# A change to a kernel

A Trainium2 kernel in raw Bass. Each change is traced through the code before it is run; then its result is given, and at the end why.

## The inputs

From the reference program:

~~~python
D_MODEL = 1024
BATCH = 1
SEQ = 512
DEPTH = 1
HEAD_DIM = 64
NSA_HEADS = 8
NSA_KV_HEADS = 2
NSA_REP = NSA_HEADS // NSA_KV_HEADS
CMP_LEN = 32
CMP_STRIDE = 16
CMP_HIDDEN = 256
SLC_LEN = 64
SLC_COUNT = 16
WINDOW = 512
DSA_HEADS = 8
KV_LATENT = 128
IDX_HEADS = 8
IDX_DIM = 64
IDX_TOPK_MAX = 256
N_HEADS_TOTAL = NSA_HEADS + DSA_HEADS
MIX_WIDTH = N_HEADS_TOTAL * HEAD_DIM
N_BUCKETS = 32
BUCKET_EXACT = 16
BUCKET_MAX_DIST = 128
N_EXPERTS = 32
TOP_K = 4
D_EXPERT = D_MODEL
SWIGLU_LIMIT = 7.0
SWIGLU_ALPHA = 1.702
MOE_BLOCK = 128
Q_BLOCK = 128
SLC_Q_BLOCK = 32
FORCE_SCORE = 1e4
LN_EPS = 1e-5
RMS_EPS = 1e-6
DEEPNORM_ALPHA = (2 * DEPTH) ** 0.25
DEEPNORM_BETA = (8 * DEPTH) ** -0.25
IN_COLS = sum(IN_SPLITS)
kernel_name = 'hybrid_nsa_dsa_moe_deepnorm_block'
~~~

The reference program's inputs, by name, type and shape:

~~~text
x: float32 [1, 512, 1024]
c: float32 [1, 1024]
w_ada: float32 [1, 1024, 6144]
b_ada: float32 [1, 6144]
w_in: float32 [1, 1024, 2528]
cmp_k_pos: float32 [1, 32, 64]
cmp_k_w1: float32 [1, 2048, 256]
cmp_k_w2: float32 [1, 256, 64]
cmp_v_pos: float32 [1, 32, 64]
cmp_v_w1: float32 [1, 2048, 256]
cmp_v_w2: float32 [1, 256, 64]
ckv_gain: float32 [1, 128]
kidx_gain: float32 [1, 64]
kidx_bias: float32 [1, 64]
w_uk: float32 [1, 8, 128, 64]
w_uv: float32 [1, 8, 128, 64]
nsa_out_gain: float32 [1, 512]
dsa_out_gain: float32 [1, 512]
rel_bias: float32 [32, 16]
w_out: float32 [1, 1024, 1024]
ln1_gain: float32 [1, 1024]
ln1_bias: float32 [1, 1024]
w_router: float32 [1, 1024, 32]
b_router: float32 [1, 32]
w_gate: float32 [1, 32, 1024, 1024]
b_gate: float32 [1, 32, 1024]
w_up: float32 [1, 32, 1024, 1024]
b_up: float32 [1, 32, 1024]
w_down: float32 [1, 32, 1024, 1024]
b_down: float32 [1, 32, 1024]
ln2_gain: float32 [1, 1024]
ln2_bias: float32 [1, 1024]
~~~

## The kernel

This version passes the check below. Parts that the changes do not touch are left out, as marked.

~~~python
import math
from contextlib import ExitStack
import concourse.bass as bass
import numpy as np
from concourse import mybir
T = 512
D = 1024
P = 128
QT = T // P
KC = D // P
DH = 64
NH = 8
NG = 2
# ... lines 14 to 18 left out
NE = 32
TOPK_EXP = 4
# ... lines 21 to 42 left out
NOWHERE = 4096
C_ID, C_TRI, C_IOTA, C_CMASK, C_CAUS, C_TV, C_W = 0, 128, 256, 384, 512, 640, 644
M_J, M_IOTA, M_TIE, M_THR, M_K, M_PAR, M_E, M_W = 0, 1, 33, 66, 82, 210, 338, 339
FIRST_A, FIRST_B = 0, 1
def build_layer(nc, a, out):
    f32, bf16, i32, u32 = mybir.dt.float32, mybir.dt.bfloat16, mybir.dt.int32, mybir.dt.uint32
    ALU, ACT, AX = mybir.AluOpType, mybir.ActivationFunctionType, mybir.AxisListType
    ds = bass.ds
    ctx = ExitStack()
    with ctx:
        def sb(name, shape, dt=f32):
            return ctx.enter_context(nc.sbuf_tensor(name, shape, dt))
        def sem(name):
            return ctx.enter_context(nc.semaphore(name))
# ... lines 57 to 61 left out
        ringf = ring[:, :, :].rearrange("p a b -> p (a b)")
        hTf = hT[:, :, :].rearrange("p a b -> p (a b)")
        w_in = ringf[:, 0:KC * IN_COLS].rearrange("p (k n) -> p k n", k=KC)
        ada1 = att[:, :].rearrange("p (k n) -> p k n", k=KC)
        def part(first, *shape):
# ... lines 67 to 69 left out
            v = att[:, first:first + n]
# ... lines 71 to 89 left out
        X = pa[:, 2048:4096].rearrange("p (s g t) -> p s g t", s=2, g=NG)
        PT = ringf[:, 16384:19456].rearrange("p (u h n) -> p u h n", u=3, h=2)
# ... lines 92 to 101 left out
        cst = sb("cst", [P, C_W])
        ident = cst[:, C_ID:C_ID + P]
# ... lines 104 to 106 left out
        cbias = sb("cbias", [P, NKK, NH])
# ... lines 108 to 127 left out
        w2 = ringf[:, 20224:20480].rearrange("p (s f d) -> p s f d", s=2, f=2)
        wukv = ringf[:, 20480:21504].rearrange("p (s h d) -> p s h d", s=2, h=NH)
        sel_s = ringf[:, 21504:23040].rearrange("p (q t) -> p q t", q=3)
        E_sb = ringf[0:16, 21504:21504 + EW]
        selm = ringf[:, 23040:23808].bitcast(bf16).rearrange("p (q t) -> p q t", q=3)
        ada_bias = ringf[:, 20480:21504].rearrange("p (u n) -> p u n", u=4)
        rst, msq, rtmp = small[:, 580:584], small[:, 584:588], small[:, 588:592]
        ones = ringf[:, 24096:24224]
        cone = ringf[:, 24320:24576].bitcast(bf16)
        banks = ctx.enter_context(nc.psum_tensor("banks", [P, 8, 512], f32))
        bank = [banks[:, n, :] for n in range(8)]
# ... lines 139 to 141 left out
        w_out = ringf[:, 8192:16384].rearrange("p (k n) -> p k n", k=KC)
        ada_ring = [ringf[:, n * 4096:(n + 1) * 4096].rearrange("p (k n) -> p k n", k=KC) for n in range(4)]
# ... lines 144 to 148 left out
        yt = ringf[:, 16384:18432].rearrange("p (u n) -> p u n", u=2)
        h2 = ringf[:, 18432:20480].rearrange("p (u n) -> p u n", u=2)
        h2T = ringf[:, 20480:21504].rearrange("p (k t) -> p k t", k=KC)
        ada_part = ringf[:, 22016:22784].rearrange("p (u n) -> p u n", u=3)
        w_rt = ringf[:, 23808:24064].rearrange("p (k e) -> p k e", k=KC)
        b_rt = ringf[:, 24064:24096]
        ms = master[:, :, :].rearrange("p a b -> p (a b)")
        cb = cbias[:, :, :].rearrange("p a b -> p (a b)")
        TG = cb[:, 0:198].bitcast(bf16).rearrange("p (q e n) -> p q e n", q=QT, n=3)
        posr = cb[:, 200:332].rearrange("p (q n) -> p q n", q=QT)
        moe_cst = cb[:, 332:365]
        iota4 = moe_cst[:, M_IOTA:M_IOTA + GT].unsqueeze(1).to_broadcast([P, 4, GT])
        TGk = cb[:, 365:377].bitcast(bf16).rearrange("p (q n) -> p q n", q=QT)
        base_i, ends_i, done7_i = cb[:, 377:409].bitcast(i32), cb[:, 445:448].bitcast(i32), cb[:, 413:445].bitcast(i32)
        slot_tok, backv, warm = cb[:, 409:410], cb[:, 410:411], cb[:, 411:412]
        perm_i, done_i = identb[:, 0:64].bitcast(i32), identb[:, 64:128].bitcast(i32)
        land_i = ms[:, 0:NX + 2].bitcast(i32)
        G2 = cst[:, 256:512]
        item_i = cst[:, 512:512 + NXL].bitcast(i32)
        lnst = misc[:, 768:816].rearrange("p (q n) -> p q n", q=QT)
        lnmv = misc[:, 816:824].rearrange("p (q n) -> p q n", q=QT)
        lnr = misc[:, 824:832].rearrange("p (n q) -> p n q", q=QT)
        val = misc[:, 832:840].rearrange("p (n v) -> p n v", v=2)
# ... lines 172 to 177 stand in the diff
        tc = ringf[0:NE, 22272:22272 + M_W - M_TIE]
        tie, thr = tc[:, 0:33], tc[:, M_THR - M_TIE:M_THR - M_TIE + 16]
        kth, parity = tc[:, M_K - M_TIE:M_K - M_TIE + NX], tc[:, M_PAR - M_TIE:M_PAR - M_TIE + NX]
        ecol = tc[:, M_E - M_TIE:M_E - M_TIE + 1]
        steps = ringf[0:NE, 22592:23120].rearrange("p (e k) -> p e k", k=16)
        n33, key = ringf[0:NE, 23120:23153], ringf[0:NE, 23160:23193]
        tA, tB, tC = (ringf[0:NE, 23200 + 32 * n:23232 + 32 * n] for n in range(3))
        ccol = [ringf[0:NE, 23296 + n:23297 + n] for n in range(24)]
        WP = ringf[0:NE, 23328:23408].bitcast(bf16)
        diagG = ringf[0:NE, 23408:23424].bitcast(bf16)
        colsb = ringf[0:NE, 23424:23426].bitcast(bf16)
        Wf = ringf[0:NE, 23440:23568]
        trib = identb
        gcl = cst[:, 0:256]
        sig, ucl = (bank[n][:, 0:256] for n in (5, 6))
        yb, xg = (misc[:, 256 * n:256 * n + 256] for n in range(2))
        hTe = misc[:, 512:768].rearrange("p (k t) -> p k t", k=KC)
# ... lines 195 to 201 left out
        acc = ringf[:, 0:4096].rearrange("p (q n) -> p q n", q=QT)
        ft = ringf[:, 4096:8192].rearrange("p (q n) -> p q n", q=QT)
# ... lines 204 to 211 left out
        def loaded(name):
            if name not in loads:
                loads[name] = sem("ld_" + name)
            return loads[name]
# ... lines 216 to 251 left out
        s_O, s_oev, s_sq = sem("pair_done"), sem("pair_in_sbuf"), sem("squares_ready")
        s_ss, s_rt, s_mix = sem("squares_summed"), sem("inverse_roots_ready"), sem("mix_ready")
# ... lines 254 to 256 left out
        s_cS, s_cSub, s_cExp, s_cN = sem("cmp_logits"), sem("cmp_shifted"), sem("cmp_exp"), sem("cmp_probs")
        s_cT, s_cTev = sem("cmp_T"), sem("cmp_T_in_sbuf")
        s_hTa, s_gsig, s_tab, s_idb = sem("hT_ready_act"), sem("gates_ready"), sem("table_row_ready"), sem("square_bf16_ready")
        s_quart, s_qev = sem("ada_quarters_done"), sem("ada_quarters_in_sbuf")
# ... lines 261 to 267 stand in the diff
        s_free, s_open = sem("ring_part_free"), sem("expert_banks_open")
        s_wg = [sem(f"gate_up{k}_loaded") for k in range(KC)]
        s_wd = [sem(f"down{q}_loaded") for q in range(4)]
        s_bg, s_bd = sem("gate_up_bias_loaded"), sem("down_bias_loaded")
# ... lines 272 to 294 left out
        def half_of(h):
            return slice(h * DH, (h + 1) * DH)
# ... lines 297 to 308 left out
        def _(sp):
            def load(name, dst, src):
                sp.dma_start(dst, src).then_inc(loaded(name), 16)
            def row_load(n, src):
                dst = rows[n] if n < 5 else arena[:, 19 + n, :]
                load("rows", dst, src.to_broadcast([P, D]))
# ... lines 315 to 317 left out
            load("cst", cst[:, :], a["k_cst"])
# ... lines 319 to 330 left out
            with nc.allow_non_contiguous_dma(reason="small vectors with features on partitions"):
# ... lines 332 to 334 left out
                for half in range(2):
                    hs = slice(half * DH, (half + 1) * DH)
# ... lines 337 to 347 left out
            sp.wait_ge(loaded("tab"), 48)
# ... lines 349 to 363 left out
            for s, src in enumerate((kcT, vcT)):
                for g in range(NG):
                    for lp in range(2):
                        sp.dma_start(X[lp * DH:(lp + 1) * DH, s, g, 0:T - 1],
# ... lines 368 to 375 left out
            for n, c in enumerate((2, 4, 3, 5)):
                for j in range(4):
                    c0 = c * D + 256 * j
                    load("ada_bias", ada_bias[32 * j:32 * j + 32, n, :], a["b_ada"][:, c0:c0 + 256].to_broadcast([32, 256]))
            sp.wait_ge(s_sel, 3)
            load("w_rt", w_rt, a["w_router"][0].rearrange("(k p) n -> p k n", p=P))
            load("w_rt", b_rt, a["b_router"].to_broadcast([P, NE]))
# ... lines 383 to 391 left out
            def row_of(first, n):
                return first + n if type(first) is int else ds(first + n, 1)
            def gate_up_load(k, e, first, m):
                dst = arena[:, row_of(first, 2 * k + m), :]
                if type(first) is not int:
                    dst = dst.rearrange("p a n -> p (a n)")
                src = a["w_up" if m else "w_gate"][0, e].rearrange("a (p k) n -> k p (a n)", k=KC)[k]
                sp.dma_start(dst, src).then_inc(s_wg[k], 16)
            def down_load(q, e, first):
                rows2 = slice(first + 16 + 2 * q, first + 18 + 2 * q) if type(first) is int else ds(first + (16 + 2 * q), 2)
# ... lines 402 to 408 left out
            eA, eB = slice(FIRST_A, FIRST_A + 1), slice(FIRST_B, FIRST_B + 1)
            sp.wait_ge(s_quart, 4)
            for k in range(4):
                for m in range(2):
                    gate_up_load(k, eA, 0, m)
# ... lines 414 to 423 left out
            sp.wait_ge(loaded("ada_d"), 16)
# ... lines 425 to 434 left out
            sp.wait_ge(loaded("b_exp"), 48)
            def second(k):
                if k < 4:
                    sp.wait_ge(s_wg[k], 32)
                for m in range(2):
                    gate_up_load(k, eB, 24, m)
            for k in (2, 4, 5, 6, 7):
                second(k)
            def rows_out(q):
                sp.wait_ge(s_h2, q + 1)
                sp.dma_start(h2_rows[q * P:(q + 1) * P, :], h2[:, q % 2, :]).then_inc(s_h2st[q % 2], 16)
                sp.wait_ge(s_x1, q + 1)
# ... lines 447 to 469 stand in the diff
                sp.wait_ge(s_h2st[n], 32)
            sp.wait_ge(s_rT, QT)
            for q in (0, 1):
                down_load(q, eA, 0)
            sp.wait_ge(s_tables, 1)
            for q in (2, 3):
                down_load(q, eA, 0)
# ... lines 477 to 481 left out
            with sp.Fori(2, NE) as x:
# ... lines 483 to 486 left out
                first = b * 24
# ... lines 488 to 490 left out
                for k in range(KC):
                    if k == KC - 1:
# ... lines 493 to 495 left out
                    sp.wait_ge(s_wg[k], x * 32)
                    for m in range(2):
                        gate_up_load(k, e, first, m)
# ... lines 499 to 501 left out
                for q in range(4):
# ... lines 503 to 507 left out
                    down_load(q, e, first)
# ... lines 509 to 519 left out
        def _(pool):
            pool.wait_ge(loaded("cst"), 16)
            nc.gpsimd.memset(cone, 1.0)
            nc.gpsimd.memset(ones, 1.0)
            nc.gpsimd.tensor_copy(identb[:, :], ident).then_inc(s_idb, 1)
            pool.wait_ge(s_X, 16 * 8)
            pool.wait_ge(loaded("small"), 16 * 14)
            nc.gpsimd.memset(blk_pads, 0.0).then_inc(s_blk, 1)
            for s in range(2):
                for g in range(NG):
                    base = X[:, s, g, :]
                    for lh in range(2):
                        v = base[:, 16 * lh:16 * lh + 496].rearrange("p (c l m) -> p l c m", l=8, m=2)[:, :, :, 0]
                        nc.gpsimd.tensor_tensor(
                            blk[s][:, 2 * lh:2 * lh + 2, :, CP * g:CP * g + NCMP], v.rearrange("p (a b) c -> p a b c", b=4),
                            pos2[:, s, 8 * lh:8 * lh + 8].rearrange("p (a b) -> p a b", b=4).unsqueeze(3).to_broadcast([P, 2, 4, NCMP]),
                            ALU.add).then_inc(s_blk, 1)
            own = [0]
            def link(ins):
                own[0] += 1
                ins.then_inc(chain_s["pool"], 1)
                pool.wait_ge(chain_s["pool"], own[0])
            def squares(p):
                pool.wait_ge(s_oev, p + 1)
                n, first = p // 4, p % 4 == 0
                own_sq = sqs[n] if first else sq[:, 2 * n + 1, :]
                if first:
# ... lines 547 to 549 left out
                if p == NH - 1:
# ... lines 551 to 554 left out
            pool.wait_ge(s_cTev, 2)
            for p in range(NH - 1):
                squares(p)
            pool.wait_ge(s_S, 2 * NS)
            nc.gpsimd.tensor_copy(trib[:, :], cst[:, C_TRI:C_TRI + P]).then_inc(s_idb, 1)
# ... lines 560 to 565 stand in the diff
            nc.gpsimd.tensor_scalar(ln1g, ln1g, ALPHA, None, ALU.mult)
            nc.gpsimd.tensor_scalar(ln1b, ln1b, ALPHA, None, ALU.mult).then_inc(s_ab, 1)
            for q in range(QT):
                pool.wait_ge(s_xh, q + 1)
                pool.wait_ge(s_ab, 1)
# ... lines 571 to 614 left out
        def _(pe):
            pe.wait_ge(loaded("tab"), 32)
# ... lines 617 to 620 left out
            for n in range(17):
                last = nc.tensor.matmul(bank[7][:, n * NH:(n + 1) * NH], onehot[:, 384 + 16 * n:384 + 16 * n + P], tab[0:33, 0:NH],
                                        start=True, stop=True)
            last.then_inc(s_cb, 1)
            pe.wait_ge(loaded("x"), 16)
            pe.wait_ge(loaded("cst"), 16)
            def x_transposes(k):
                for q in range(QT):
                    last = nc.tensor.transpose(XB[k][:, q * P:(q + 1) * P],
                                               xn[:, q, k * P:(k + 1) * P], ident)
# ... lines 631 to 638 left out
            for k in range(KC):
                if k % 2 == 0:
                    pe.wait_ge(loaded(f"ada{k // 2}"), 16)
                for c in range(4):
                    last = nc.tensor.matmul(bank[7][32 * c:32 * c + 32, :], siluc[:, k:k + 1].to_broadcast([P, 32]),
                                            ada1[:, k, c * 512:(c + 1) * 512], start=(k == 0), stop=(k == KC - 1))
            last.then_inc(s_quart, 1)
            pe.wait_ge(s_qev, 1)
            for j in range(4):
                last = nc.tensor.transpose(bank[7][:, j * P:(j + 1) * P], ada_rows1[:, j * P:(j + 1) * P], ident)
# ... lines 649 to 659 left out
            def after_projection(i):
                if i == 6:
                    pe.wait_ge(s_nat, 1)
                    for q in range(QT):
                        nc.tensor.transpose(bank[4][:, q * P:(q + 1) * P], nat[:, q, N_CKV:N_CKV + P], ident)
                        last = nc.tensor.transpose(bank[5][:, q * P:(q + 1) * P], kin[:, q, :], ident)
# ... lines 666 to 680 left out
                if i == 14:
# ... lines 682 to 684 left out
                    pe.wait_ge(loaded("w1"), 64)
# ... lines 686 to 708 left out
                if i == 19:
                    pe.wait_ge(s_gTev, 1)
                    pe.wait_ge(s_kvev, 8)
                    pe.wait_ge(loaded("small"), 16 * 14)
# ... lines 713 to 722 left out
            for i, (tr, where, _dst) in enumerate(proj):
                if i in (0, 4, 8, 12, 16):
                    pe.wait_ge(loaded(f"w_in{i // 4}"), 16 * sum(w_in_part(m[1]) == i // 4 for m in W_IN_MOVES))
# ... lines 726 to 745 left out
            def quarters_part(i, m):
                if m == 0:
                    pe.wait_ge(loaded(f"ada{i}"), 48)
# ... lines 749 to 770 left out
            def roots_spread(n):
                pe.wait_ge(s_rt, n + 1)
                for q in range(QT):
                    last = nc.tensor.matmul(bank[4 if n else 7][:, q * P:(q + 1) * P], rst[:, q:q + 1].to_broadcast([P, P]), ident,
                                            start=True, stop=True)
                last.then_inc(s_rb, 1)
            def mixed(q, n, k0, k1):
                for k in range(k0, k1):
                    pe.wait_ge(s_mix, k + 1 if k >= 4 else 4)
                    last = nc.tensor.matmul(YB[q][n][:, :], mixT[:, k, q * P:(q + 1) * P], w_out[:, k, n * 512:(n + 1) * 512],
                                            start=(k == 0), stop=(k == KC - 1))
                if k1 == KC:
                    last.then_inc(s_y, 1)
            def beside(s):
                if s in (6, 8):
                    g = (s - 6) // 2
                    pe.wait_ge(s_cN, g + 1)
                    for q in range(QT):
                        last = nc.tensor.transpose(bank[7 - g][:, q * P:(q + 1) * P], Pc[g][:, q * P:(q + 1) * P], ident)
# ... lines 790 to 794 left out
                if s == 48:
                    pe.wait_ge(loaded("w_out"), 48)
                    mixed(0, 0, 0, 3)
# ... lines 798 to 821 left out
            def transposes(s):
# ... lines 823 to 826 left out
                for half in range(2):
                    for kb in range(q + 1):
                        last = nc.tensor.transpose(bank[3 + half][:, kb * P:(kb + 1) * P], Sb[:, s % 4, half, kb * P:(kb + 1) * P], ident)
                last.then_inc(s_T, 1)
            def outputs(s):
# ... lines 832 to 836 left out
                if begins and p >= 2:
                    pe.wait_ge(s_oev, p - 1)
# ... lines 839 to 848 left out
                if p < 4 and s == last_step(p):
                    pe.wait_ge(s_cTev, 2)
                    rows32 = slice(CP * p, CP * p + CP)
# ... lines 852 to 864 left out
            mixed(0, 1, 0, 2)
            sum_of_squares(1)
            mixed(0, 0, 3, 4)
            mixed(0, 1, 2, 4)
            mixed(1, 0, 0, 1)
            roots_spread(1)
            mixed(1, 0, 1, 4)
            for n in range(2):
                mixed(0, n, 4, KC)
# ... lines 874 to 907 stand in the diff
                    nc.tensor.matmul(bank[5][:, q * NE:(q + 1) * NE], trib[:, :] if q2 == q else cone[:, 0:P], selb[:, q2, :],
                                     start=(q2 == 0), stop=(q2 == q))
            for q in range(QT):
                nc.tensor.matmul(bank[6][0:NE, 0:NE], cone[:, 0:NE], selb[:, q, :], start=(q == 0), stop=(q == QT - 1))
            for q in range(QT):
                last = nc.tensor.matmul(bank[6][0:NE, NE:NE + 1], selb[:, q, :], cone[:, 0:1], start=(q == 0), stop=(q == QT - 1))
# ... lines 914 to 916 left out
            last.then_inc(s_open, 1)
            def slots():
                for q in range(QT):
                    last = nc.tensor.matmul(bank[4][:, 0:6], OH[:, q, :], TGk[:, q, :], start=(q == 0), stop=(q == QT - 1))
# ... lines 921 to 927 stand in the diff
            nc.tensor.matmul(bank[6][0:1, 384:416], colsb[:, 2:3], WP[:, NX:NX + NE], start=True, stop=True)
            nc.tensor.matmul(bank[6][0:1, 416:448], colsb[:, 3:4], WP[:, NX:NX + NE], start=True, stop=True).then_inc(s_pos, 1)
            def strip(j):
                return slice(GT * j, GT * j + GT)
            def quarter(j):
                return slice(256 * j, 256 * j + 256)
            def two(v):
                return v.rearrange("p (m n) -> p m n", m=2)
            def gate_up(b, k, landed):
                pe.wait_ge(s_wg[k], landed)
                for j in range(4):
                    last = nc.tensor.matmul(two(bank[2 * b][strip(j), :]), hTe[:, k, :],
                                            arena[:, 24 * b + 2 * k:24 * b + 2 * k + 2, quarter(j)],
                                            start=False, stop=(k == KC - 1), skip_group_check=True)
                last.then_inc(s_a if k == KC - 1 else s_gu, 1)
# ... lines 943 to 959 left out
            pe.wait_ge(loaded("cst"), 48)
            pe.wait_ge(s_gb, 1)
            pe.wait_ge(s_xe, 1)
            for k in range(KC):
# ... lines 964 to 1011 left out
        def _(act):
            act.wait_ge(loaded("bada"), 32)
            nc.scalar.activation(siluc, cT, ACT.Sigmoid).then_inc(s_silu, 1)
            act.wait_ge(s_quart, 1)
            nc.scalar.activation(ada_rows1, bank[7][:, :], ACT.Copy).then_inc(s_qev, 1)
            act.wait_ge(s_adaT, 2)
            for k in (1, 3, 5, 7):
                act.wait_ge(s_xT, k + 1)
                nc.scalar.activation(hT[:, k, :], XB[k][:, :], ACT.Identity, bias=adaT[:, k:k + 1],
                                     scale=adaT[:, 8 + k:9 + k]).then_inc(s_hTa, 1)
            def projected(i):
# ... lines 1023 to 1026 left out
                nc.scalar.activation(dst, src, ACT.Copy, scale=1.0 if sc is None else sc).then_inc(s_pev[1], 1)
# ... lines 1028 to 1033 left out
            def after_projection(i):
# ... lines 1035 to 1041 left out
                if i == 7:
                    act.wait_ge(s_ctr, 1)
                    act.wait_ge(loaded("small"), 16 * 14)
                    nc.scalar.activation(ckvT, bank[4][:, :], ACT.Copy, scale=ckvg).then_inc(s_cev, 1)
                    nc.scalar.activation(kiT, bank[5][:, :], ACT.Identity, scale=kig, bias=kib).then_inc(s_cev, 1)
# ... lines 1047 to 1049 left out
                if i in (13, 17):
                    for j in range(4):
                        act.wait_ge(s_kv, j + 1 if i == 13 else j + 5)
                        nc.scalar.activation((kdT if i == 13 else vd)[:, j, :], bank[4 + j][:, :], ACT.Copy).then_inc(s_kvev, 1)
# ... lines 1054 to 1062 left out
                if i == 18:
                    act.wait_ge(s_gT, 1)
                    nc.scalar.activation(geluT, bank[4][:, 0:256].rearrange("p (f n) -> p f n", f=2), ACT.Copy).then_inc(s_gTev, 1)
                if i == 19:
                    act.wait_ge(s_cmp, 1)
                    nc.scalar.activation(kcmpT[:, :], bank[5][:, 0:CP], ACT.Copy)
                    nc.scalar.activation(vc4, bank[4][:, 0:P].rearrange("p (g d) -> p g d", g=NG), ACT.Copy).then_inc(s_cmpev, 1)
# ... lines 1070 to 1073 left out
            def pair_out(p):
# ... lines 1075 to 1078 left out
                nc.scalar.activation(mixT[:, p, :], bank[5 + p % 2][:, :], ACT.Copy).then_inc(s_oev, 1)
            def beside(s):
                if s in (2, 4):
                    g = (s - 2) // 2
                    act.wait_ge(s_cSub, g + 1)
                    nc.scalar.activation(Pc[g], Pc[g], ACT.Exp, scale=-1.0).then_inc(s_cExp, 1)
                if s in (7, 9):
                    g = (s - 7) // 2
                    act.wait_ge(s_cT, g + 1)
                    nc.scalar.activation(PcT[g], bank[7 - g][:, :], ACT.Copy).then_inc(s_cTev, 1)
                for p in range(NH - 1):
                    if s == last_step(p) + 4:
                        pair_out(p)
            for s in range(NS + 2):
                if s < NS:
                    n = (STEPS[s][2] + 1) * P
                    for u in (2 * s, 2 * s + 1):
                        act.wait_ge(s_ttr, u + 1)
                        nc.scalar.activation(Sb[:, s % 4, u % 2, 0:n], Sb[:, s % 4, u % 2, 0:n], ACT.Exp, scale=-1.0, bias=umin[:, u:u + 1],
                                             accum_out=usum[:, u:u + 1]).then_inc(s_exp, 1)
                beside(s)
                if s >= 2:
# ... lines 1101 to 1103 left out
                        act.wait_ge(s_PV, s - 4)
                    nc.scalar.activation(PT[:, (s - 2) % 3, :, 0:n], banks[:, 3:5, 0:n], ACT.Copy).then_inc(s_Tev, 1)
            pair_out(NH - 1)
            def h2T_evac(q):
# ... lines 1108 to 1126 stand in the diff
                nc.scalar.activation(sig, gcl, ACT.Sigmoid, scale=1.702).then_inc(s_sig, 1)
            act.wait_ge(s_tables, 1)
            n_items = act.value_load(ends_i[0:1, 0:1], min_val=NE, max_val=NX)
            sigmoid(1, 1)
# ... lines 1131 to 1137 left out
            def link(ins):
                own[0] += 1
                ins.then_inc(chain_s["act"], 1)
                act.wait_ge(chain_s["act"], own[0])
            def root(q, scale):
                nc.scalar.activation(lnr[:, 0, q:q + 1], lnr[:, 0, q:q + 1], ACT.Sqrt, scale=scale).then_inc(s_lr, 1)
            for q in range(1, QT):
                act.wait_ge(s_al[q], 16)
                link(nc.scalar.activation(ft[:, q, :], acc[:, q, :], ACT.Copy, accum_out=lnst[:, q, 0:1]))
                link(nc.scalar.activation(lnmv[:, q, 0:1], lnst[:, q, 0:1], ACT.Copy, scale=-1.0 / D))
# ... lines 1148 to 1150 left out
                link(nc.scalar.activation(ft[:, q, :], acc[:, q, :], ACT.Square, bias=lnmv[:, q, 0:1], accum_out=lnst[:, q, 1:2]))
                link(nc.scalar.activation(lnr[:, 0, q:q + 1], lnst[:, q, 1:2], ACT.Copy, scale=1.0 / D, bias=1e-5))
                root(q, 1.0)
        @block.vector
        def _(dve):
            own = [0]
            def link(ins):
                own[0] += 1
                ins.then_inc(chain_s["dve"], 1)
                dve.wait_ge(chain_s["dve"], own[0])
            dve.wait_ge(loaded("tab"), 32)
# ... lines 1162 to 1170 left out
            nc.vector.tensor_copy(cbias[:, 25:41, :], bank[7][:, 0:128].rearrange("p (n h) -> p n h", h=NH))
            nc.vector.tensor_copy(cbias[:, 41:NKK, :], bank[7][:, 128:136].unsqueeze(1).to_broadcast([P, NKK - 41, NH])).then_inc(s_cbsb, 1)
            dve.wait_ge(s_ada, 1)
            dve.wait_ge(loaded("bada"), 32)
# ... lines 1175 to 1184 left out
            for i in range(0, 8, 2):
# ... lines 1186 to 1189 left out
                if i == 2:
# ... lines 1191 to 1204 left out
                    nc.vector.tensor_scalar(wis, nat[:, :, N_WI:N_WI + NH], 8 ** -0.5 * DH ** -0.5, None, ALU.mult)
                    dve.wait_ge(s_sqrt, 2)
                    nc.vector.reciprocal(rs4, rs4)
                    link(nc.vector.reciprocal(rk4, rk4))
                    for q in range(QT):
                        c = nat[:, q, N_CKV:N_CKV + P]
                        nc.vector.tensor_scalar(c, c, rs4[:, q:q + 1], None, ALU.mult)
                        for half in range(2):
                            last = nc.vector.tensor_scalar(kin[:, q, half * DH:(half + 1) * DH], nat[:, q, N_KI:N_KI + DH],
                                                           mv[:, q, 0:1], rk4[:, q:q + 1], ALU.subtract, ALU.mult)
# ... lines 1215 to 1217 left out
            def index_scores(q):
# ... lines 1219 to 1233 left out
                link(nc.vector.tensor_tensor(sel_s[:, q - 1, q * P:(q + 1) * P], sel_s[:, q - 1, q * P:(q + 1) * P],
                                             cst[:, C_CAUS:C_CAUS + P], ALU.add))
# ... lines 1236 to 1261 left out
            dve.wait_ge(loaded("tab"), 48)
# ... lines 1263 to 1270 left out
            def biased(s, half):
                b, p, q = STEPS[s]
                n, u = (q + 1) * P, 2 * s + half
                if half == 0:
                    dve.wait_ge(loaded(f"master{p % 2}"), 32 * (p // 2 + 1))
# ... lines 1276 to 1298 left out
            def cmp_shift(g):
                dve.wait_ge(s_cS, 1)
                cb = bass.AP(tensor=cbias[:, :, :].tensor, offset=31 * NH + 4 * g,
                             ap=[list(cbias[:, :, :].ap[0]), [8 * NH, QT], [1, 4], [-NH, CP]])
                link(nc.vector.tensor_tensor(quads(Pc[g]), quads(bank[7 - g][:, :]), cb, ALU.add))
                link(nc.vector.tensor_reduce(cm[:, 0, :, :], quads(Pc[g]), AX.X, ALU.min))
                nc.vector.tensor_tensor(quads(Pc[g]), quads(Pc[g]), cm[:, 0, :, :].unsqueeze(3).to_broadcast([P, QT, 4, CP]),
                                        ALU.subtract).then_inc(s_cSub, 1)
            def cmp_sum(g):
                dve.wait_ge(s_cExp, g + 1)
                cmask = cst[:, C_CMASK:C_CMASK + QT * CP].rearrange("p (q c) -> p q c", q=QT).unsqueeze(2).to_broadcast([P, QT, 4, CP])
                link(nc.vector.tensor_tensor(quads(Pc[g]), quads(Pc[g]), cmask, ALU.mult))
                link(nc.vector.tensor_reduce(cm[:, 1, :, :], quads(Pc[g]), AX.X, ALU.add))
            def cmp_weight(g):
                link(nc.vector.scalar_tensor_tensor(cm[:, 2, :, :], cm[:, 1, :, :], 0.0, cm[:, 1, :, :], ALU.is_equal, ALU.add))
                link(nc.vector.reciprocal(cm[:, 3, :, :], cm[:, 2, :, :]))
                gates = gsig[:, :, 12 * g:12 * g + 12].rearrange("p q (j b) -> p q j b", b=3)[:, :, :, 0]
                link(nc.vector.tensor_tensor(cm[:, 3, :, :], cm[:, 3, :, :], gates, ALU.mult))
                nc.vector.tensor_tensor(quads(Pc[g]), quads(Pc[g]), cm[:, 3, :, :].unsqueeze(3).to_broadcast([P, QT, 4, CP]),
                                        ALU.mult).then_inc(s_cN, 1)
            def quarters_used(n):
                dve.wait_ge(loaded("ada_bias"), 256)
# ... lines 1321 to 1323 left out
            def mean_squares(n):
                dve.wait_ge(s_ss, n + 1)
                link(nc.vector.tensor_scalar(msq, bank[3 if n else 7][:, 0:QT], 1.0 / 512, 1e-6, ALU.mult, ALU.add))
                link(nc.vector.tensor_scalar(rst.bitcast(i32), msq.bitcast(i32), -0.5, float(0x5f3759df), ALU.mult, ALU.add))
            def newton(last):
# ... lines 1329 to 1331 left out
                if last:
                    ins.then_inc(s_rt, 1)
                else:
                    link(ins)
            def scaled(n, first, end):
                dve.wait_ge(s_rb, n + 1)
                for k in range(4 * n + first, 4 * n + end):
# ... lines 1339 to 1355 left out
            for s in range(NS + 1):
                if s < NS:
                    biased(s, 0)
                if s >= 1:
                    dve.wait_ge(s_exp, 2 * s)
                    own[0] += 1
                    nc.vector.reciprocal(rsum[:, 2 * s - 2:2 * s], usum[:, 2 * s - 2:2 * s]).then_inc(chain_s["dve"], 1)
# ... lines 1363 to 1371 left out
            scaled(1, 0, 4)
            def statistics(src, q):
                for half in range(2):
                    last = nc.vector.bn_stats(lnst[:, q, half * 6:(half + 1) * 6], src[:, half * 512:(half + 1) * 512])
# ... lines 1376 to 1385 stand in the diff
                link(nc.vector.tensor_scalar(sel[:, q, :], lg[:, q, :], m8[:, q, 3:4], 0.0, ALU.is_gt, ALU.add, accum_out=rsm[:, 1, q:q + 1]))
                nc.vector.tensor_scalar(rsm[:, 2, q:q + 1], rsm[:, 1, q:q + 1], -1.0, float(TOPK_EXP), ALU.mult, ALU.add)
                link(nc.vector.tensor_tensor_scan(cum4[:, q, :], cone[:, 0:NE], eq4[:, q, :], 0.0, ALU.mult, ALU.add))
                link(nc.vector.scalar_tensor_tensor(cum4[:, q, :], cum4[:, q, :], rsm[:, 2, q:q + 1], eq4[:, q, :], ALU.is_le, ALU.mult))
                link(nc.vector.tensor_tensor(sel[:, q, :], sel[:, q, :], cum4[:, q, :], ALU.add))
                nc.vector.tensor_copy(selb[:, q, :], sel[:, q, :]).then_inc(s_selb, 1)
# ... lines 1392 to 1397 stand in the diff
                    dve.wait_ge(s_h2, q - 1)
                for half in range(2):
                    hs = slice(half * 512, (half + 1) * 512)
                    dve.wait_ge(s_y, 2 * q + half + 1)
                    last = nc.vector.tensor_tensor(t[:, hs], YB[q][half][:, :], g1r[:, hs], ALU.mult)
                last.then_inc(s_yrd, 1)
                dve.wait_ge(s_yrd, q + 1)
# ... lines 1405 to 1407 left out
                link(nc.vector.reciprocal(lnr[:, 1, q:q + 1], lnr[:, 0, q:q + 1]))
                nc.vector.tensor_scalar(t, t, lnmv[:, q, 0:1], lnr[:, 1, q:q + 1], ALU.subtract, ALU.mult).then_inc(s_xh, 1)
                dve.wait_ge(s_xh, q + 1)
                if q == 0:
                    dve.wait_ge(s_ab, 1)
                if q >= 2:
                    dve.wait_ge(s_h2st[q % 2], 16)
# ... lines 1415 to 1424 stand in the diff
            def activations_transposed(ready, free):
                dve.wait_ge(s_act, ready)
                dve.wait_ge(s_c, free)
                nc.vector.transpose(actT, gcl.rearrange("p (t q c) -> p q c t", q=4, c=2)).then_inc(s_at, 1)
            def one_hot(e):
                for q in range(QT):
                    nc.vector.tensor_scalar(OH[:, q, :].rearrange("p (j t) -> p j t", j=4), iota4, posr[:, q, e], backv, ALU.subtract, ALU.is_equal)
                nc.vector.tensor_scalar(backv, backv, -0.5 * GT, None, ALU.add)
                nc.vector.tensor_copy(TGk[:, :, 3:6], TG[:, :, e, :].rearrange("p q a n -> p q (a n)")).then_inc(s_oh, 1)
            def moved_on(summed, before, after, weighted):
                dve.wait_ge(s_idx, summed)
                dve.wait_ge(s_ws, before)
                nc.vector.tensor_copy(held, val[:, 0:3, :]).then_inc(s_val, 1)
                dve.wait_ge(s_val, after)
                dve.wait_ge(s_yb, weighted)
                nc.vector.tensor_copy(val[:, 1:4, :], held).then_inc(s_ws, 1)
            def slot_values(done, after):
                dve.wait_ge(s_rtm, done)
                nc.vector.tensor_reduce(val[:, 0, 1:2], bank[4][:, 3:6], AX.X, ALU.add)
                nc.vector.tensor_reduce(slot_tok, bank[4][:, 0:3], AX.X, ALU.add).then_inc(s_val, 1)
                dve.wait_ge(s_val, after)
                nc.vector.tensor_scalar(idx_g, slot_tok, 4.0, moe_cst[:, M_J:M_J + 1], ALU.mult, ALU.add)
                nc.vector.tensor_scalar(val[:, 0, 0:1], slot_tok, 4.0, moe_cst[:, M_J:M_J + 1], ALU.mult, ALU.add).then_inc(s_idx, 1)
            def scatter_indices(moved, landed):
                dve.wait_ge(s_ws, moved)
                dve.wait_ge(s_sc, landed)
                nc.vector.tensor_copy(idx_s, val[:, 3, 0:1]).then_inc(s_ix, 1)
            def weighted(b, moved, free):
                dve.wait_ge(s_ws, moved)
                dve.wait_ge(s_sc, free)
                nc.vector.scalar_tensor_tensor(yb, bank[2 * b + 1][:, 0:256], val[:, 3, 1:2], G2, ALU.mult, ALU.mult).then_inc(s_yb, 1)
# ... lines 1456 to 1462 left out
                dve.wait_ge(s_yb, read)
                dve.sem_inc(s_dpast, 1)
                nc.vector.stream_shuffle(bank[2 * b + 1][:, 0:256], brow[:, b, 512:768], [1] * GT).then_inc(s_db, 1)
            def load_of(m):
# ... lines 1467 to 1497 stand in the diff
            dve.sem_inc(s_pr, 1)
            dve.sem_inc(s_act, 1)
            dve.sem_inc(s_c, 1)
            dve.sem_inc(s_yb, 2)
            dve.wait_ge(s_pos, 1)
            link(nc.vector.scalar_tensor_tensor(cum4, bank[5][:, 0:128].rearrange("p (q e) -> p q e", q=QT), 1e4, sel, ALU.add, ALU.mult))
            link(nc.vector.tensor_scalar(cum4, cum4, -1e4, None, ALU.add))
            nc.vector.tensor_copy(posr[:, :, FIRST_A], cum4[:, :, FIRST_A])
            link(nc.vector.tensor_scalar(posr[:, :, FIRST_B], cum4[:, :, FIRST_B], 0.5 * GT, None, ALU.add))
            one_hot(slice(FIRST_A, FIRST_A + 1))
# ... lines 1508 to 1511 left out
            one_hot(slice(FIRST_B, FIRST_B + 1))
            moved_on(1, 1, 2, 2)
            (rank, cum, total, inA1, sumA, gap, fill, inA, turn, second, place, nA, before, rest, start, pos, nB, pairs, ending,
# ... lines 1515 to 1519 left out
            def row_of(col, dst):
                link(nc.vector.transpose(dst, col.to_broadcast([NE, NE])))
            link(nc.vector.tensor_tensor(steps, bank[6][0:NE, 0:NE + 1].unsqueeze(2).to_broadcast([NE, NE + 1, 16]),
                                         thr.unsqueeze(1).to_broadcast([NE, NE + 1, 16]), ALU.is_gt))
            link(nc.vector.tensor_reduce(n33, steps, AX.X, ALU.add))
            link(nc.vector.tensor_scalar(n33, n33, 1.0, None, ALU.max))
            nc.vector.tensor_reduce(total, n_row, AX.X, ALU.add)
            link(nc.vector.scalar_tensor_tensor(key, n33, float(NE), tie, ALU.mult, ALU.add))
            nc.vector.tensor_scalar(tB, key_row, key_col, 0.0, ALU.is_gt, ALU.add, accum_out=rank)
            link(nc.vector.tensor_scalar(tA, key_row, key_col, None, ALU.is_ge))
            total_where(tA, cum)
            link(nc.vector.tensor_scalar(inA1, cum, 2.0, total, ALU.mult, ALU.is_le))
            row_of(inA1, tA)
            total_where(tA, sumA)
            link(nc.vector.scalar_tensor_tensor(gap, total, 0.5, sumA, ALU.mult, ALU.subtract))
            link(nc.vector.tensor_scalar(fill, rank, gap, float(NE - 1), ALU.add, ALU.is_ge))
# ... lines 1536 to 1555 left out
            nc.vector.tensor_scalar(diagG, ident[0:NE, 0:NE], start, None, ALU.mult)
            nc.vector.tensor_scalar(WP[:, NX:NX + NE], kth[:, 0:NE], pos, None, ALU.is_equal)
# ... lines 1558 to 1562 left out
            nc.vector.scalar_tensor_tensor(WP[:, 0:NX], parity, second, Wf, ALU.is_equal, ALU.mult).then_inc(s_selb, 1)
# ... lines 1564 to 1569 left out
            nc.vector.tensor_scalar(item_i[0:1, 0:NX], bank[6][0:1, 64:64 + NX], float(NE), None, ALU.add)
            nc.vector.tensor_scalar(perm_i[0:1, :], bank[6][0:1, 64 + NX:64 + NX + NE], float(NE), None, ALU.add)
# ... lines 1572 to 1575 left out
            nc.vector.scalar_tensor_tensor(posr[:, :, 0:NE], bank[5][:, 128:160].unsqueeze(1).to_broadcast([P, QT, NE]), 16.0, cum4,
# ... lines 1577 to 1579 left out
            one_hot(expert_of(slice(2, 3)))
# ... lines 1581 to 1616 left out
            dve.wait_ge(loaded("rows"), 112)
# ... lines 1618 to 1627 left out
def constants():
# ... lines 1629 to 1636 left out
    cst = np.zeros((P, C_W), np.float32)
# ... lines 1638 to 1671 left out
~~~

## The check

Each version is built for the chip and then run in the instruction-level simulator with its race detector on. The run must end, and the outputs must be finite and agree with the reference within bounds. A version can fail by a data race, a semaphore race, a deadlock, NaN or inf, wrong values, a read of memory that it has not written, or a refusal by the build. The simulator fills memory that was never written with NaN and refuses most reads of bytes that still belong to an earlier tile.

## Change 1, to the kernel above

~~~diff
--- before.py
+++ after.py
@@ -172,6 +172,7 @@
         held = misc[:, 840:846].rearrange("p (n v) -> p n v", v=2)
         idx_g, idx_s = misc[:, 846:847].bitcast(u32), misc[:, 847:848].bitcast(u32)
         lg, sel, eq4, cum4, ex4 = (ringf[:, 21504 + 128 * n:21632 + 128 * n].rearrange("p (q e) -> p q e", q=QT) for n in range(5))
+        fresh = ringf[:, 23568:23696].rearrange("p (q e) -> p q e", q=QT)
         selb = ringf[:, 22144:22208].bitcast(bf16).rearrange("p (q e) -> p q e", q=QT)
         m8 = ringf[:, 22208:22240].rearrange("p (q n) -> p q n", q=QT)
         rsm = ringf[:, 22240:22272].rearrange("p (n q) -> p n q", q=QT)
@@ -261,7 +262,7 @@
         s_y, s_yrd = sem("w_out_done"), sem("y_used")
         s_lv, s_lr, s_xh, s_h2, s_h2st = sem("ln_var"), sem("ln_root"), sem("xhat_ready"), sem("h2_ready"), [sem(f"h2_stored{n}") for n in range(2)]
         s_ab, s_x1 = sem("ln_rows_ready"), sem("x1_ready")
-        s_rT, s_rTev, s_rl, s_rlv, s_rex, s_rnm = sem("h2_transposed"), sem("h2T_in_sbuf"), sem("router_logits"), sem("router_logits_used"), sem("router_exp"), sem("router_max")
+        s_rT, s_rTev, s_rl, s_rex, s_rnm = sem("h2_transposed"), sem("h2T_in_sbuf"), sem("router_logits"), sem("router_exp"), sem("router_max")
         s_selb, s_pos, s_tables = sem("selected_ready"), sem("positions_done"), sem("tables_ready")
         s_zero, s_zst = sem("zero_ready"), sem("moe_output_begun")
         s_gb, s_db = sem("gate_up_bias_in_bank"), sem("down_bias_in_bank")
@@ -447,23 +448,23 @@
                 sp.dma_start(acc_rows[q * P:(q + 1) * P, :], x1[:, q, :]).then_inc(s_zst, 16)
             rows_out(0)
             rows_out(1)
-            sp.wait_ge(s_free, 1)
+            rows_out(2)
             sp.wait_ge(s_idb, 2)
             load("cst", moe_cst, a["k_moe"][:, 0:M_TIE])
             load("cst", tc, a["k_moe"][0:NE, M_TIE:M_W])
             sp.wait_ge(s_mix, 8)
+            sp.wait_ge(s_free, 1)
+            for k in range(4, KC):
+                sp.wait_ge(s_wg[k], 32)
+                for m in range(2):
+                    gate_up_load(k, eA, 0, m)
+            rows_out(3)
             for b, e in enumerate((eA, eB)):
                 if b:
                     sp.wait_ge(s_bg, 16)
                     sp.wait_ge(s_bd, 16)
                 bias_load(s_bg, 0, 512, e, b)
                 bias_load(s_bd, 512, 768, e, b)
-            for k in range(4, KC):
-                sp.wait_ge(s_wg[k], 32)
-                for m in range(2):
-                    gate_up_load(k, eA, 0, m)
-            rows_out(2)
-            rows_out(3)
             for k in (0, 1, 3):
                 second(k)
             for n in range(2):
@@ -560,6 +561,9 @@
             squares(NH - 1)
             pool.wait_ge(loaded("rows"), 80)
             pool.wait_ge(s_PV, NS)
+            pool.wait_ge(s_rt, 2)
+            link(nc.gpsimd.memset(fresh, 1.0))
+            nc.gpsimd.memset(fresh[:, :, 0:1], 0.0)
             link(nc.gpsimd.tensor_tensor(h2[:, 0, :], ln1b, sc2r, ALU.mult))
             nc.gpsimd.tensor_tensor(sc2r, sc2r, ln1g, ALU.mult)
             link(nc.gpsimd.tensor_tensor(sh2r, sh2r, h2[:, 0, :], ALU.add))
@@ -874,34 +878,38 @@
             mixed(1, 1, 0, 4)
             for n in range(2):
                 mixed(1, n, 4, KC)
-            def router(q):
+            def router_transposes(q):
                 pe.wait_ge(s_h2, q + 1)
-                if q:
-                    pe.wait_ge(s_rTev, 2 * q)
+                if q >= 2:
+                    pe.wait_ge(s_rTev, 2 * q - 2)
+                b = 3 if q % 2 else 5
                 for k in range(KC):
-                    last = nc.tensor.transpose(bank[5 + k // 4][:, (k % 4) * P:(k % 4 + 1) * P], h2[:, q % 2, k * P:(k + 1) * P], ident)
+                    last = nc.tensor.transpose(bank[b + k // 4][:, (k % 4) * P:(k % 4 + 1) * P], h2[:, q % 2, k * P:(k + 1) * P], ident)
                 last.then_inc(s_rT, 1)
+            def router_logits(q):
                 pe.wait_ge(s_rTev, 2 * q + 2)
-                if q:
-                    pe.wait_ge(s_rlv, q)
                 for k in range(KC):
-                    last = nc.tensor.matmul(bank[7][:, 0:NE], h2T[:, k, :], w_rt[:, k, :], start=(k == 0), stop=(k == KC - 1))
+                    last = nc.tensor.matmul(bank[7 if q < 3 else 0][:, q * NE:(q + 1) * NE], h2T[:, k, :], w_rt[:, k, :], start=(k == 0), stop=(k == KC - 1))
                 last.then_inc(s_rl, 1)
-            for q in range(2, QT):
-                if q == 3:
-                    pe.wait_ge(s_yrd, 2)
-                for n in range(2):
-                    mixed(q, n, 0, KC)
-                if q == 2:
-                    pe.wait_ge(loaded("w_rt"), 32)
-                    pe.wait_ge(s_oev, NH)
-                    router(0)
+            for n in range(2):
+                mixed(2, n, 0, KC)
+            pe.wait_ge(s_yrd, 2)
+            mixed(3, 0, 0, KC)
+            pe.wait_ge(loaded("w_rt"), 32)
+            pe.wait_ge(s_oev, NH)
+            router_transposes(0)
+            mixed(3, 1, 0, KC)
             pe.wait_ge(s_y, 2 * QT)
             pe.sem_inc(s_free, 1)
-            router(1)
-            router(2)
-            router(3)
-            pe.wait_ge(s_selb, QT)
+            router_logits(0)
+            pe.wait_ge(s_yrd, 3)
+            router_transposes(1)
+            router_transposes(2)
+            for q in (1, 2):
+                router_logits(q)
+            router_transposes(3)
+            router_logits(3)
+            pe.wait_ge(s_selb, 2)
             pe.wait_ge(s_idb, 2)
             for q in range(QT):
                 for q2 in range(q + 1):
@@ -921,7 +929,7 @@
                 last.then_inc(s_rtm, 1)
             pe.wait_ge(s_oh, 1)
             slots()
-            pe.wait_ge(s_selb, QT + 1)
+            pe.wait_ge(s_selb, 3)
             nc.tensor.matmul(bank[5][:, 128:160], cone[0:NE, 0:P], diagG, start=True, stop=True)
             nc.tensor.matmul(bank[6][0:1, 64:224], colsb[:, 0:1], WP, start=True, stop=True)
             nc.tensor.matmul(bank[6][0:1, 224:384], colsb[:, 1:2], WP, start=True, stop=True)
@@ -1108,19 +1116,20 @@
                 act.wait_ge(s_rT, q + 1)
                 if q:
                     act.wait_ge(s_rl, q)
+                b = 3 if q % 2 else 5
                 for n in range(2):
-                    nc.scalar.activation(h2T[:, 4 * n:4 * n + 4, :], bank[5 + n][:, :].rearrange("p (k t) -> p k t", k=4), ACT.Copy).then_inc(s_rTev, 1)
+                    nc.scalar.activation(h2T[:, 4 * n:4 * n + 4, :], bank[b + n][:, :].rearrange("p (k t) -> p k t", k=4), ACT.Copy).then_inc(s_rTev, 1)
             for q in range(QT):
-                if q >= 2:
-                    h2T_evac(q - 2)
+                if q == QT - 1:
+                    h2T_evac(0)
                 act.wait_ge(s_lv, q + 1)
                 nc.scalar.activation(lnr[:, 0, q:q + 1], lnr[:, 0, q:q + 1], ACT.Sqrt).then_inc(s_lr, 1)
-            h2T_evac(2)
-            for q in range(QT):
-                if q == QT - 1:
-                    h2T_evac(3)
-                act.wait_ge(s_rnm, q + 1)
-                nc.scalar.activation(ex4[:, q, :], lg[:, q, :], ACT.Exp, bias=rsm[:, 0, q:q + 1]).then_inc(s_rex, 1)
+            for q in (1, 2, 3):
+                h2T_evac(q)
+            act.wait_ge(s_rnm, 1)
+            nc.scalar.activation(ex4[:, 0:3, :], ex4[:, 0:3, :], ACT.Exp).then_inc(s_rex, 1)
+            act.wait_ge(s_rnm, 2)
+            nc.scalar.activation(ex4[:, 3, :], lg[:, 3, :], ACT.Exp, bias=rsm[:, 0, 3:4]).then_inc(s_rex, 1)
             def sigmoid(read, free):
                 act.wait_ge(s_gdr, read)
                 act.wait_ge(s_pr, free)
@@ -1376,10 +1385,28 @@
                 link(last)
                 link(nc.vector.bn_aggr(lnmv[:, q, :], lnst[:, q, :].rearrange("p (a b) -> p a b", a=2)))
                 return nc.vector.tensor_scalar(lnr[:, 0, q:q + 1], lnmv[:, q, 1:2], 1e-5, None, ALU.add)
+            def choices():
+                dve.wait_ge(s_rl, 3)
+                qs, n = slice(0, 3), 3
+                lgs, chosen, equal, cum = lg[:, qs, :], sel[:, qs, :], eq4[:, qs, :], cum4[:, qs, :]
+                link(nc.vector.tensor_tensor(lgs, bank[7][:, 0:n * NE].rearrange("p (q e) -> p q e", q=n), b_rt.unsqueeze(1).to_broadcast([P, n, NE]), ALU.add))
+                for q in range(n):
+                    last = nc.vector.max(m8[:, q, :], lg[:, q, :])
+                link(last)
+                fourth = m8[:, qs, 3:4].to_broadcast([P, n, NE])
+                nc.vector.tensor_tensor(ex4[:, qs, :], lgs, m8[:, qs, 0:1].to_broadcast([P, n, NE]), ALU.subtract).then_inc(s_rnm, 1)
+                nc.vector.tensor_tensor(equal, lgs, fourth, ALU.is_equal)
+                link(nc.vector.tensor_tensor(chosen, lgs, fourth, ALU.is_gt))
+                link(nc.vector.tensor_reduce(rsm[:, 1, qs], chosen, AX.X, ALU.add))
+                link(nc.vector.tensor_tensor_scan(cum4[:, qs, :].rearrange("p q e -> p (q e)"), fresh[:, qs, :].rearrange("p q e -> p (q e)"),
+                                                  equal.rearrange("p q e -> p (q e)"), 0.0, ALU.mult, ALU.add))
+                link(nc.vector.tensor_tensor(cum, cum, rsm[:, 1, qs].unsqueeze(2).to_broadcast([P, n, NE]), ALU.add))
+                link(nc.vector.scalar_tensor_tensor(cum, cum, float(TOPK_EXP), equal, ALU.is_le, ALU.mult))
+                link(nc.vector.tensor_tensor(chosen, chosen, cum, ALU.add))
+                nc.vector.tensor_copy(selb[:, qs, :], chosen).then_inc(s_selb, 1)
             def choice(q):
                 dve.wait_ge(s_rl, q + 1)
-                nc.vector.tensor_tensor(lg[:, q, :], bank[7][:, 0:NE], b_rt, ALU.add).then_inc(s_rlv, 1)
-                dve.wait_ge(s_rlv, q + 1)
+                link(nc.vector.tensor_tensor(lg[:, q, :], bank[0][:, q * NE:(q + 1) * NE], b_rt, ALU.add))
                 link(nc.vector.max(m8[:, q, :], lg[:, q, :]))
                 nc.vector.tensor_scalar(rsm[:, 0, q:q + 1], m8[:, q, 0:1], -1.0, None, ALU.mult).then_inc(s_rnm, 1)
                 nc.vector.tensor_scalar(eq4[:, q, :], lg[:, q, :], m8[:, q, 3:4], None, ALU.is_equal)
@@ -1392,6 +1419,15 @@
             dve.wait_ge(loaded("x"), 32)
             dve.wait_ge(loaded("rows"), 80)
             for q in range(QT):
+                if q == 3:
+                    nc.vector.memset(TG, 0.0)
+                    nc.vector.memset(posr, -1e4)
+                    nc.vector.memset(TGk, -float(NOWHERE))
+                    nc.vector.memset(val, 0.0)
+                    link(nc.vector.memset(backv, 0.0))
+                    for q2 in range(QT):
+                        nc.vector.tensor_copy(TGk[:, q2, 0:1], cst[:, C_TV:C_TV + 1])
+                        nc.vector.memset(TGk[:, q2, 1:2], float(P * q2))
                 t = yt[:, q % 2, :]
                 if q >= 2:
                     dve.wait_ge(s_x1, q - 1)
@@ -1415,10 +1451,7 @@
                     dve.wait_ge(s_rT, q - 1)
                 link(nc.vector.tensor_tensor(h2[:, q % 2, :], t, sc2r, ALU.mult))
                 nc.vector.tensor_tensor(h2[:, q % 2, :], h2[:, q % 2, :], sh2r, ALU.add).then_inc(s_h2, 1)
-                if q == 1:
-                    dve.wait_ge(loaded("w_rt"), 32)
-                if q >= 2:
-                    choice(q - 2)
+            dve.wait_ge(loaded("w_rt"), 32)
             def rows_transposed(landed):
                 dve.wait_ge(s_g, landed)
                 nc.vector.transpose(hTe, xg.rearrange("p (t k) -> p k t", k=KC)).then_inc(s_xe, 1)
@@ -1467,31 +1500,17 @@
                 return dve.value_load(land_i[0:1, ds(m, 1)], min_val=0, max_val=NE - 1) * 16 + 16
             def expert_of(k):
                 return ds(dve.value_load(item_i[0:1, k], min_val=0, max_val=NE), 1)
-            nc.vector.memset(TG, 0.0)
-            nc.vector.memset(posr, -1e4)
-            nc.vector.memset(TGk, -float(NOWHERE))
-            nc.vector.memset(val, 0.0)
-            link(nc.vector.memset(backv, 0.0))
-            for q in range(QT):
-                nc.vector.tensor_copy(TGk[:, q, 0:1], cst[:, C_TV:C_TV + 1])
-                nc.vector.memset(TGk[:, q, 1:2], float(P * q))
-            def weights(first, end):
-                dve.wait_ge(s_rex, end)
-                qs = slice(first, end)
-                link(nc.vector.tensor_tensor(ex4[:, qs, :], ex4[:, qs, :], sel[:, qs, :], ALU.mult))
-                link(nc.vector.tensor_reduce(rsm[:, 3, qs], ex4[:, qs, :], AX.X, ALU.add))
-                link(nc.vector.reciprocal(rsm[:, 4, qs], rsm[:, 3, qs]))
-                for q in range(first, end):
-                    last = nc.vector.tensor_scalar(ex4[:, q, :], ex4[:, q, :], rsm[:, 4, q:q + 1], None, ALU.mult)
-                link(last)
-                for n in range(3):
-                    link(nc.vector.tensor_copy(TG[:, qs, 0:NE, n], ex4[:, qs, :]))
-                    if n < 2:
-                        link(nc.vector.tensor_tensor(ex4[:, qs, :], ex4[:, qs, :], TG[:, qs, 0:NE, n], ALU.subtract))
-            choice(2)
-            weights(0, 3)
+            choices()
             choice(3)
-            weights(3, 4)
+            dve.wait_ge(s_rex, 2)
+            link(nc.vector.tensor_tensor(ex4, ex4, sel, ALU.mult))
+            link(nc.vector.tensor_reduce(rsm[:, 3, :], ex4, AX.X, ALU.add))
+            link(nc.vector.reciprocal(rsm[:, 4, :], rsm[:, 3, :]))
+            link(nc.vector.tensor_tensor(ex4, ex4, rsm[:, 4, :].unsqueeze(2).to_broadcast([P, QT, NE]), ALU.mult))
+            for n in range(3):
+                link(nc.vector.tensor_copy(TG[:, :, 0:NE, n], ex4))
+                if n < 2:
+                    link(nc.vector.tensor_tensor(ex4, ex4, TG[:, :, 0:NE, n], ALU.subtract))
             dve.wait_ge(loaded("cst"), 48)
             nc.vector.tensor_copy(idx_s, moe_cst[:, M_J:M_J + 1])
             dve.sem_inc(s_ws, 1)
~~~

### Trace

1. Hunks in order.
- H1: new view `fresh`, ringf columns 23568:23696.
- H2: `s_rlv` removed.
- H3: SP reorder. `rows_out(2)` moves early, `s_free` now guards only the gate/up loads k=4..7, and the bias loads follow `rows_out(3)`.
- H4: Pool waits `s_rt >= 2`, then two memsets of `fresh`.
- H5: PE router split. Transposes go to banks 5,6 (even q) or 3,4 (odd q). Logits go to bank 7 columns q*32 for q<3 and bank 0 columns 96:128 for q=3. The `s_selb` wait becomes 2.
- H6: the later `s_selb` wait becomes 3.
- H7: ACT evacuation order and banks, two Exp calls.
- H8: DVE `choices()` for q=0..2; `choice` reads bank 0.
- H9: memsets of TG, posr, TGk, val, backv move into trip q=3.
- H10: `choice` leaves the loop; the `w_rt` wait follows it.
- H11: weights computed once for all four q.

2. `fresh` placement. `Wf` ends at 23568 and `w_rt` begins at 23808, so neither overlaps. `selm` spans 23040:23808 and does overlap. The memsets follow `pool.wait_ge(s_PV, NS)`, after all attention steps. The reader of `selm` is left out. The first memset is linked before the second. The second carries no increment, but later linked Pool instructions lead to `s_ab`, which DVE waits on at q=0, long before `choices()`. Each Q7 core keeps its own partitions here. Written before read.

3. Semaphore counts. `s_selb`: `choices()` gives 1, `choice(3)` gives 2, the `WP` line gives 3, matching PE's waits of 2 and 3. `s_rnm`: 1 from `choices()`, 2 from `choice(3)`; ACT waits 1 and 2. `s_rex` reaches 2 and DVE waits 2. `s_rl` reaches 4; `choices()` waits 3, `choice(3)` waits 4. Each has one incrementing engine, and the counts agree.

4. Can the new order deadlock?
- PE `router_transposes(0)` needs `s_h2 >= 1`, from DVE trip 0, which needs only `s_y >= 2`.
- ACT runs roots 0,1,2, then `h2T_evac(0)`, then root 3. Root 2 needs DVE trip 2, `s_y >= 6`, from `mixed(2, n)`, issued earlier.
- DVE trip 2 waits `s_rT >= 1` (done) and `s_h2st[0] >= 16` (`rows_out(0)`). Trip 3 waits `s_y >= 8` and `s_rT >= 2`.
- PE after `mixed(3,1)`: `router_logits(0)` waits `s_rTev >= 2`, given by evac(0) after root 2. `s_yrd >= 3` comes from trip 2. `router_transposes(1)` needs `s_h2 >= 2` and gives `s_rT = 2`. `router_transposes(2)` needs `s_h2 >= 3` and `s_rTev >= 2`.
- Root 3 needs `s_lv = 4`, issued in trip 3 before its `s_rT` wait. Then evac(1) needs `s_rT >= 2`, `s_rl >= 1`; logits(1) gives `s_rl = 2`; evac(2) gives `s_rTev = 6`; logits(2) follows.
- `router_transposes(3)` needs `s_h2 = 4`, `s_rTev >= 4`; evac(3) needs `s_rl >= 3`.
- SP `rows_out(2)` needs `s_h2 >= 3` and `s_x1 >= 3`; neither printed producer waits on a load placed after it.
The chain has no cycle.

5. Transpose banks. Banks 5,6 for q=2 are rewritten after `s_rTev >= 2`, the q=0 evacuation; banks 3,4 for q=3 after `s_rTev >= 4`. `h2T` is overwritten only after `s_rl >= q`. The definition of `YB` is left out. The added `pe.wait_ge(s_yrd, 3)` stands before the first write to banks 3,4, so every `YB[0..2]` read has finished by then. Bank 0 for q=3: `s_h2 >= 4` lies after `s_yrd = 4`, so all `YB` reads are done.

6. Bank 7 with three groups. Does `start=True` at q=1 spoil q=0? The Trainium skill, PSUM — Partial Sum Buffer, states that the first matmul clears the written bits of the whole bank but not the data. Each group of eight matmuls finishes before the next starts, so columns 0:32 and 32:64 keep their sums. DVE reads columns 0:96 after `s_rl >= 3`, and the next PE logits go to bank 0, so no PE write meets that read. This is what replaces `s_rlv`.

7. `choices()`, same-engine order. The Trainium skill, VectorE: DVE Perf Modes, warns that a read right after a write on DVE needs a semaphore or an intervening op. `lgs` is linked; the last `max` is linked; `equal` is unlinked but the following `is_gt` is linked, the pattern `choice` uses for `eq4`. The reduce, the scan and the rest up to the copy into `selb` are linked. The first instruction has one PSUM input only. All SBUF inputs start at partition 0. ACT's Exp on `ex4[:, 0:3]` follows `s_rnm >= 1`, carried by the subtract itself.

8. Values. The scan is state·fresh + equal; `fresh` is 0 at column 0 of each q, so the count restarts per tile. The old test was cum ≤ 4 − count; the new is cum + count ≤ 4, the same. exp(lg − max) is unchanged. `rsm[:, 3, :]` and `rsm[:, 4, :]` cover all four q; `sel` is fully written after `choice(3)`. `b_rt` is covered by `loaded("w_rt") >= 32`.

9. Moved memsets. TG, posr, TGk and backv alias `cbias`, whose printed readers are earlier DVE attention steps. `val` lies in `misc` 832:840, beside `lnr` 824:832, disjoint. The `TGk` column writes follow the linked `backv` memset. `cst[:, C_TV]` is column 640, loaded at the start; `item_i` is written later. Other owners of `misc` 832:840 are left out.

10. SP loads that lost `s_free`. `load("cst", moe_cst, ...)` writes cb 332:365 and `load("cst", tc, ...)` writes ringf 22272 onward, 306 columns to 22578. Is an earlier user still live? `tc` overlaps `sel_s` and `ada_part` (22016:22784). The loads now follow `rows_out(2)`: `s_h2 >= 3` means DVE finished trip 2, after all its attention work and after its wait on `s_y >= 6`, which places PE past the attention steps. In the new order `s_free` would add only the `mixed(3, 1)` reads of `w_out` and `mixT`, neither in these ranges. The gate/up loads k=4..7 keep `s_free`. The posr memset ends at 332 and TGk starts at 365, so the DMA into 332:365 touches neither.

11. Bias loads moved later. They now follow `rows_out(3)`, needing `s_h2 = 4` and `s_x1 = 4`, which come from the norm loop. Their consumers are in the expert phase. The `s_wg[k] >= 32` waits keep their place before the eA loads, so their meaning holds.

12. Weighing. No printed line shows a cycle, a miscounted semaphore or an unordered access. The riskiest new access is the PE transpose into banks 3,4, closed by `pe.wait_ge(s_yrd, 3)` and, for q=3, `s_rTev >= 4`; next is the early `tc` load, closed by `s_h2 >= 3`. A remaining race would rest on the unprinted `YB` and `selm` lines. The forecast is a pass.

Verdict before the run: it passes the check (chance of passing: 70 in 100).

### Result

The version passed the check. It also gave the right result on a Trainium2 chip.

## Why change 1 passed

A near version failed with a data race:

~~~text
PsumBankConflict: PSUM bank conflict (core 0): PE WRITE(banks) and the earlier DVE READ(banks) both use PSUM bank 7, partitions 0-31, and nothing orders them: the earlier instruction is DVE instruction #643 and engine PE is only synchronized with DVE instructions through #642.
Prior Instruction I-4681 : DVE TensorTensor wait:S[router_logits]>=3 out=[dt.float32@arena_set+21504:[[49152, 128], [1, 96]]] in=[dt.float32@banks_set+3584:[[4096, 128], [1, 96]], dt.float32@arena_set+24064:[[49152, 128], [0, 3], [1, 32]]] op=AluOpType.add  update:S[own_dve]++1
[cut]
~~~

From that version to this one:

~~~diff
--- before.py
+++ after.py
@@ -890,5 +890,5 @@
                 pe.wait_ge(s_rTev, 2 * q + 2)
                 for k in range(KC):
-                    last = nc.tensor.matmul(bank[7][:, q * NE:(q + 1) * NE], h2T[:, k, :], w_rt[:, k, :], start=(k == 0), stop=(k == KC - 1))
+                    last = nc.tensor.matmul(bank[7 if q < 3 else 0][:, q * NE:(q + 1) * NE], h2T[:, k, :], w_rt[:, k, :], start=(k == 0), stop=(k == KC - 1))
                 last.then_inc(s_rl, 1)
             for n in range(2):
@@ -1407,5 +1407,5 @@
             def choice(q):
                 dve.wait_ge(s_rl, q + 1)
-                link(nc.vector.tensor_tensor(lg[:, q, :], bank[7][:, q * NE:(q + 1) * NE], b_rt, ALU.add))
+                link(nc.vector.tensor_tensor(lg[:, q, :], bank[0][:, q * NE:(q + 1) * NE], b_rt, ALU.add))
                 link(nc.vector.max(m8[:, q, :], lg[:, q, :]))
                 nc.vector.tensor_scalar(rsm[:, 0, q:q + 1], m8[:, q, 0:1], -1.0, None, ALU.mult).then_inc(s_rnm, 1)
~~~

The weak place is PSUM bank 7 once `s_rlv` is gone. `choices()` starts after `s_rl >= 3` and reads `bank[7][:, 0:n * NE]`, 96 columns, while PE goes on to `router_logits(3)`. The latest DVE increment PE has waited on by then is `s_h2 >= 4` in `router_transposes(3)`, which DVE issues just before that read. The path through `s_rTev >= 8` passes ACT waits on `s_rT` and `s_rl`, both raised by PE.

The near version wrote q=3 to bank 7, columns 96:128. Its message names the read: `banks_set+3584` (7 × 512), 96 columns, output at 21504 (`lg`), DVE #643, with PE synchronized only through #642. The line naming the PE instruction is cut from the message. Between the `s_h2 >= 4` wait and `pe.wait_ge(s_selb, 2)`, the only PE write to bank 7 in that version is the group of q=3 logits matmuls.

The columns are disjoint, but the deciding rule, from the Trainium skill, PSUM — Partial Sum Buffer, and matched by the message, is per bank and quadrant: two engines there at once collide whatever the addresses. The near version on a chip: not run. Before this change `pe.wait_ge(s_rlv, q)` ordered each logits write after the previous read. Now `bank[7 if q < 3 else 0]` moves q=3 away, and `choice` reads `bank[0]` after `s_rl >= 4`.

The trace in hindsight. Step 6 decided it: the q=3 logits go to bank 0 while DVE reads bank 7. Step 12 ranked the transposes into banks 3,4 as riskiest instead; the near version failed at bank 7.

Step 4 is false in "needs only `s_y >= 2`": trip 0 also waits `loaded("x") >= 32`, `loaded("rows") >= 80` and `s_ab >= 1`, the last now behind Pool's new `s_rt >= 2` wait. Step 1 is false in "guards only the gate/up loads k=4..7": SP's wait on `s_free` also stands before `rows_out(3)`, the bias loads and everything SP issues later; only `rows_out(2)` and the two `cst` loads moved ahead of it.

Resting on left-out lines: step 2 (reader of `selm`), step 4 (where `s_lv` is raised), step 5 (`YB` banks), step 9 (other owners of `misc`), step 10 (where `mixT` lies). The pass settles these doubts for the check: no race or deadlock was reported.

To carry over. When a change drops the semaphore that returned a PSUM bank to PE and packs results into separate columns, check each later matmul against reads still open on that bank and quadrant. It needs a wait that covers that reader, or a different bank or quadrant; disjoint columns do not suffice.
